# A change to a kernel

A Trainium2 kernel in raw Bass. Each change is traced through the code before it is run; then its result is given, and at the end why.

## The inputs

From the reference program:

~~~python
D_MODEL = 1024
BATCH = 1
SEQ = 512
DEPTH = 2
DEC_BATCH = 8
DEC_SEQ = 4
PAST_LEN = 2048
PAGE_SIZE = 128
N_EVEN = (DEPTH + 1) // 2
N_ODD = DEPTH // 2
HEAD_DIM = 64
A_HEADS = 8
A_KV_HEADS = 2
A_GROUP = A_HEADS // A_KV_HEADS
A_Q_W = A_HEADS * HEAD_DIM
A_KV_W = A_KV_HEADS * HEAD_DIM
WINDOW = 128
N_BUCKETS = 32
MAX_DISTANCE = 128
SG_GROUPS = 4
SG_GROUP_DIM = 128
SG_WIDTH = SG_GROUPS * SG_GROUP_DIM
CHUNK = 128
IN_EVEN = A_Q_W + 2 * A_KV_W + 2 * SG_WIDTH
MIX_EVEN = A_Q_W + SG_WIDTH
C_WIDTH = 512
CONV_WIDTH = 3
MLA_HEADS = 8
NOPE_DIM = 64
ROPE_DIM = 32
V_DIM = 64
Q_LORA = 768
KV_LORA = 256
ROPE_THETA = 10000.0
MLA_BLOCK = 128
IN_ODD = 3 * C_WIDTH + Q_LORA + KV_LORA + ROPE_DIM
MIX_ODD = C_WIDTH + MLA_HEADS * V_DIM
D_FF = 2816
EPS = 1e-6
NEG = -1e30
kernel_name = 'hybrid_swa_sgu_conv_mla_decoder_step'
~~~

The reference program's inputs, by name, type and shape:

~~~text
x_prompt: float32 [1, 512, 1024]
x_sample: float32 [8, 4, 1024]
cache_swa_k: float32 [1, 8, 128, 2, 64]
cache_swa_v: float32 [1, 8, 128, 2, 64]
state_conv: float32 [1, 8, 2, 512]
cache_mla_ckv: float32 [1, 160, 128, 256]
cache_mla_kpe: float32 [1, 160, 128, 32]
page_table: int32 [8, 16]
rel_bias: float32 [32, 8]
ffn1_norm: float32 [2, 1024]
ffn1_w_gate: float32 [2, 1024, 2816]
ffn1_w_up: float32 [2, 1024, 2816]
ffn1_w_down: float32 [2, 2816, 1024]
mix_norm: float32 [2, 1024]
ffn2_norm: float32 [2, 1024]
ffn2_w_gate: float32 [2, 1024, 2816]
ffn2_w_up: float32 [2, 1024, 2816]
ffn2_w_down: float32 [2, 2816, 1024]
even_w_in: float32 [1, 1024, 1792]
even_w_out: float32 [1, 1024, 1024]
attn_sinks: float32 [1, 8]
sgu_ln_g: float32 [1, 512]
sgu_ln_b: float32 [1, 512]
sgu_w: float32 [1, 4, 128, 128]
sgu_b: float32 [1, 4, 128]
odd_w_in: float32 [1, 1024, 2592]
odd_w_out: float32 [1, 1024, 1024]
conv_w: float32 [1, 3, 512]
mla_q_norm: float32 [1, 768]
mla_w_uq: float32 [1, 768, 768]
mla_kv_norm: float32 [1, 256]
mla_w_uk: float32 [1, 256, 8, 64]
mla_w_uv: float32 [1, 256, 8, 64]
final_norm: float32 [1024]
~~~

## The kernel

This version passes the check below. Parts that the changes do not touch are left out, as marked.

~~~python
from contextlib import ExitStack
import numpy as np
import concourse.bass as bass
from concourse import mybir
F32 = mybir.dt.float32
F32R = mybir.dt.float32r
I32 = mybir.dt.int32
ACT = mybir.ActivationFunctionType
ALU = mybir.AluOpType
AX = mybir.AxisListType.X
P = 128
D = 1024
SEQ = 512
DB, DS = 8, 4
NS = DB * DS
T = SEQ + NS
# ... lines 17 to 24 left out
HEADS = 8
# ... lines 26 to 28 left out
BLOCKS = SEQ // WIN
SGW = 512
SGT = SGW // P
CT = 4
Q_LORA = 768
QT = Q_LORA // P
KV_LORA = 256
KT = KV_LORA // P
NOPE, ROPE, VD = 64, 32, 64
QK = NOPE + ROPE
# ... lines 39 to 50 left out
ODD_IN = 3 * CT + QT + KT + 1
# ... lines 52 to 62 left out
def sumsq_steps(norm):
    return DT * (norm + 1) if norm < 5 else DT * (norm + 1) + QT + KT
def decoder_step(nc, d):
    ctx = ExitStack()
    with ctx:
# ... lines 68 to 99 left out
        ident = place("ident", [P, P])
# ... lines 101 to 158 left out
        w_uk_t = put("w_uk_t", [NOPE, HEADS, KV_LORA])
# ... lines 160 to 165 left out
        ckv = put("ckv", [P, KT, T])
        kpe = put("kpe", [P, T])
        conv_z = put("conv_z", [P, CT, SEQ + 2])
        conv_zs = put("conv_zs", [P, CT, DB, DS + 2])
        w_uk = put("w_uk", [P, KT, HEADS * NOPE])
        w_uv = put("w_uv", [P, KT, HEADS * VD])
# ... lines 172 to 174 left out
        kv_gain = put("kv_gain", [P, KT])
# ... lines 176 to 178 left out
        qa_new = put("qa_new", [P, KT, DB, NS])
        o_lat = put("o_lat", [P, KT, HEADS, NS])
# ... lines 181 to 187 left out
        qf = put("qf", [P, HEADS, T])
        kf = put("kf", [P, HEADS, SEQ])
        put = region(region_e, end_cq)
        v_mla = put("v_mla", [P, BLOCKS, HEADS * VD])
# ... lines 192 to 194 left out
        put = region(conv_z.manual_sbuf_range[0], conv_z.manual_sbuf_range[0] + size([P, CT, SEQ + 2]))
        pages += [put(f"page{s}", [P, KV_LORA + ROPE]) for s in range(6, 13)]
        put = region(gate.manual_sbuf_range[0], ident.manual_sbuf_range[0])
# ... lines 198 to 207 left out
        ckv_new = at("ckv_new", [DS, DB, KV_LORA], F32, w_uk_t.manual_sbuf_range[0])
        p_st = [at(f"p_st{s}", [P, PAGES, NS], F32, t.manual_sbuf_range[0]) for s, t in enumerate((cos, sin))]
        y = at("y", [P, DT, T], F32, region_e)
        ps = ctx.enter_context(nc.psum_tensor("ps", [P, 8, 512], F32))
        ps_flat = ps[:].rearrange("p b c -> p (b c)")
# ... lines 213 to 219 left out
        acc_read = sem("acc_read")
# ... lines 221 to 248 left out
        mix_done = sem("mix_done")
# ... lines 250 to 275 left out
        q_done = sem("q_done")
        kpe_done = sem("kpe_done")
        kf_ready = sem("kf_ready")
        kf_done = sem("kf_done")
        vm_ready = sem("vm_ready")
        vm_done = sem("vm_done")
        mla_scored = sem("mla_scored")
        mla_max = sem("mla_max")
        mla_exp = sem("mla_exp")
        mla_prob = sem("mla_prob")
        mla_turned = sem("mla_turned")
        mla_copied = sem("mla_copied")
        mla_out = sem("mla_out")
        qa_ready = sem("qa_ready")
        qa_done = sem("qa_done")
        new_turned = sem("new_turned")
        new_copied = sem("new_copied")
# ... lines 293 to 314 left out
        def swa_units(n):
            return sum(2 * len(swa_halves(b)) for b in range(n))
        FFNS = ((START["f0"], 0, 0), (START["f1"], 1, 2), (START["f2"], 2, 3), (START["f3"], 3, 5))
        S_EVEN, S_ODD = START["even"], START["odd"]
        EVEN_OUT, ODD_UQ = S_EVEN + EVEN_IN, S_ODD + ODD_IN
        ODD_OUT = ODD_UQ + HEADS
        LAST_G, LAST_U = S_EVEN + SGT, S_EVEN + 2 * SGT
        CQ0, CKV0, KPE = S_ODD + 3 * CT, S_ODD + 3 * CT + QT, S_ODD + 3 * CT + QT + KT
        EVEN_PIECES = BLOCKS + SGT + 1
        ODD_PIECES = CT + HEADS + 1
        SGU_PIECE, SWA_PIECE, SWA_S_PIECE = 0, SGT, SGT + BLOCKS
        CONV_PIECE, MLA_PIECE, MLA_S_PIECE = EVEN_PIECES, EVEN_PIECES + CT, EVEN_PIECES + CT + HEADS
        TURN_ORDER = [(j, i) for j in range(BLOCKS) for i in range(j, BLOCKS)]
        BY_LENGTH = list(reversed(range(BLOCKS)))
        EVEN_LOADS = 16 * (1 + 4 + 7 + 4)
        ODD_LOADS = 16 * (8 + CT)
        def panel_cols(n):
            return PANEL_K[n] * (QK if ODD_UQ <= n < ODD_OUT else P)
        def load_pages(eng, u):
            if u == 0 or u == 2:
                eng.wait_ge(table_landed, 16)
                eng.wait_ge(q_done, HEADS)
                eng.wait_ge(stored_conv, 32)
            if u in (EARLY_UNITS, EARLY_UNITS + 1):
                eng.wait_ge(qa_ready, 1)
                eng.wait_ge(qa_done, 1)
            if u >= UNIT_SLOTS:
                eng.wait_ge(values_done, (u - UNIT_SLOTS) * UNIT // PAGES + 1)
            for g in range(UNIT * u, UNIT * (u + 1)):
                page = eng.value_load(table[0:1, g:g + 1], min_val=0, max_val=N_POOL - 1)
                eng.dma_start(pages[g % len(pages)][:], d["page_pool"][bass.ds(page, 1)].rearrange("a p c -> (a p) c"))\
                   .then_inc(pages_landed[u % UNIT_SLOTS], 16)
        block = ctx.enter_context(nc.Block())
        @block.sync
        def _(sp):
            def load_panel(n, slot, cols, src, first=False):
                if not first:
                    sp.wait_ge(w_lo_done, n - 1)
                sp.dma_start(raw[slot][:, 0:cols], src).then_inc(raw_landed[slot], 16)
            def load_ffn(start, gu, down, layer, first=False):
                for c in range(CHUNKS):
                    n0 = start + c * (2 * FT + DT)
                    i0 = 0
                    if first and c == 0:
                        for s in range(2):
                            load_panel(n0 + s, s, DT * P, gu[layer, 0, s], first=True)
                        i0 = 1
                    with sp.Fori(i0, FT) as i:
                        for s in range(2):
# ... lines 364 to 380 left out
            load_matrix(ODD_OUT, d["odd_out"], 0, 2)
# ... lines 382 to 384 left out
            load_matrix(ODD_OUT, d["odd_out"], 2)
# ... lines 386 to 395 left out
        def _(pe):
            def panel(n, slot, rhs_hi, rhs_lo, k, wait_input=None, m=P):
                pe.wait_ge(w_lo_done, n + 1)
                if not (isinstance(n, int) and n < 2):
                    pe.wait_ge(acc_read, n - 1)
# ... lines 401 to 437 left out
            def mixer_out(start, pieces):
                pe.wait_ge(mix_done, pieces)
# ... lines 440 to 444 left out
            def turn_g(tt):
# ... lines 446 to 451 left out
                for g in range(SGT):
                    last = pe.transpose(ps[0:rows, 4 + tt % 4, g * P:(g + 1) * P], pre[:, g, tt * P:tt * P + rows], ident[:])
# ... lines 454 to 469 left out
            def turn_v():
                pe.wait_ge(acc_read, EVEN_OUT)
                pe.wait_ge(mix_ready, SGU_PIECE + SGT)
                for n in range(BLOCKS):
                    pe.transpose(ps[:, 4, n * P:(n + 1) * P], pre[:, 13, n * P:(n + 1) * P], ident[:])
                for b in range(DB):
                    last = pe.transpose(ps[0:DS, 5 + b // 4, (b % 4) * P:(b % 4 + 1) * P],
                                        pre[:, 13, SEQ + b * DS:SEQ + (b + 1) * DS], ident[:])
                last.then_inc(v_turned, 1)
            def swa_score(n):
                if n == 0:
                    pe.wait_ge(acc_read, EVEN_OUT)
                k0 = swa_halves(n)[0]
                for h in range(HEADS):
# ... lines 484 to 486 left out
                    last = pe.matmul(ps_flat[:, h * 2 * WIN + k0 * WIN:(h + 1) * 2 * WIN],
# ... lines 488 to 491 left out
            def swa_values(n):
# ... lines 493 to 495 left out
                for kv in range(2):
                    pe.wait_ge(swa_prob, 2 * n + kv + 1)
                    for j in swa_halves(n):
                        if u >= 3:
                            pe.wait_ge(swa_copied, u - 2)
                        for hh in range(GROUP):
                            last = pe.transpose(ps[:, 4 + u % 3, hh * WIN:(hh + 1) * WIN],
                                                prob[n % 2][:, kv * GROUP + hh, j * WIN:(j + 1) * WIN], ident[:])
                        last.then_inc(swa_turned, 1)
                        u += 1
                if n:
                    pe.wait_ge(mix_done, SWA_PIECE + n)
# ... lines 508 to 515 left out
            def swa_sample_score():
# ... lines 517 to 519 left out
                for b in range(DB):
                    r = NS * (b % 4)
                    pe.matmul(ps[r:r + NS, b // 4, 0:WIN], q_bd[:, b, :], k_cache[:, b, :], start=True, stop=True)
                    last = pe.matmul(ps[r:r + NS, b // 4, WIN:WIN + DS], q_bd[:, b, :],
                                     pre[:, 12, SEQ + b * DS:SEQ + (b + 1) * DS], start=True, stop=True)
                last.then_inc(swa_scored, 1)
            def swa_sample_values():
                pe.wait_ge(swa_prob, 2 * BLOCKS + 1)
                pe.wait_ge(swa_copied, swa_units(BLOCKS))
                for g in range(2):
                    pe.transpose(ps[:, 4, g * P:(g + 1) * P], prob_s[:, g, 0:WIN], ident[:])
                    last = pe.transpose(ps[0:DS, 5, g * P:(g + 1) * P], prob_s[:, g, WIN:WIN + DS], ident[:])
                last.then_inc(swa_turned, 1)
                pe.wait_ge(swa_copied, swa_units(BLOCKS) + 2)
                pe.wait_ge(mix_done, SWA_PIECE + BLOCKS)
# ... lines 535 to 545 left out
                    n = S_EVEN + t
                    panel(n, n % 2, hx_hi, hx_lo, DT, split_input if t == 0 else None)
                    if t == 0:
                        stats(sumsq_steps(1))
                        pe.wait_ge(even_landed, EVEN_LOADS)
                    if SGT + 1 <= t <= SGT + 5:
                        turn_g(t - SGT - 1)
                swa_score(0)
                for g in range(SGT):
                    gate_matmul(g)
                turn_v()
                for n in range(BLOCKS):
                    if n + 1 < BLOCKS:
                        swa_score(n + 1)
                    else:
                        swa_sample_score()
                    swa_values(n)
                swa_sample_values()
                mixer_out(EVEN_OUT, EVEN_PIECES)
            def rotate(src, h):
                for a in range(2):
# ... lines 567 to 586 stand in the diff
                if h == 0:
                    pe.wait_ge(kf_done, HEADS + 1)
                    pe.wait_ge(q_done, HEADS)
                for k, i in enumerate(BY_LENGTH):
                    if h:
                        pe.wait_ge(mla_exp, BLOCKS * (h - 1) + k + 1)
                    pe.matmul(ps[:, i, 0:(i + 1) * P], qf[0:QK, h, i * P:(i + 1) * P], kf[0:QK, h, 0:(i + 1) * P],
                              start=True, stop=True).then_inc(mla_scored, 1)
            def mla_turn(h):
                if h:
                    pe.wait_ge(mla_copied, 3 * h)
                else:
                    pe.wait_ge(vm_done, BLOCKS)
                for k, i in enumerate(BY_LENGTH):
                    pe.wait_ge(mla_prob, BLOCKS * h + k + 1)
                    for j in range(i + 1):
                        s = TURN_ORDER.index((j, i))
                        last = pe.transpose(ps[:, 4 + s // 4, (s % 4) * P:(s % 4 + 1) * P], p_mla[:, i * (i + 1) // 2 + j, :], ident[:])
                last.then_inc(mla_turned, 1)
            def mla_values(h):
                if h >= 2:
                    pe.wait_ge(mix_done, MLA_PIECE + h - 1)
                r = VD * (h % 2)
                for j in range(BLOCKS):
                    s = TURN_ORDER.index((j, j))
                    pe.wait_ge(mla_copied, 3 * h + (s + BLOCKS - j - 1) // 4 + 1)
                    last = pe.matmul(ps[r:r + VD, 7, j * P:SEQ], v_mla[:, j, h * VD:(h + 1) * VD], p_mla_t[:, s:s + BLOCKS - j, :],
# ... lines 614 to 620 stand in the diff
                        pe.matmul(ps[0:QK, 4, (j * HEADS + h) * NS:(j * HEADS + h + 1) * NS], w_uk_t[:, h, j * QK:(j + 1) * QK], q_h,
                                  start=True, stop=True)
                    pe.matmul(ps[0:NOPE, 5, h * NS:(h + 1) * NS], w_uk_t[:, h, 2 * QK:KV_LORA], q_h, start=True, stop=True)
                    for c in range(KT):
# ... lines 625 to 645 stand in the diff
                    last = pe.transpose(ps[0:QK, 4 + g % 2, j * PAGE:(j + 1) * PAGE], pages[g % len(pages)][:, j * QK:(j + 1) * QK], ident[:])
                last.then_inc(page_turned, 1)
            def score_page(g):
                b, p = g // PAGES, g % PAGES
                r = NS * (b % 4)
                pe.wait_ge(keys_copied[g % 2], g // 2 + 1)
                if g == 0:
                    pe.wait_ge(mla_exp, BLOCKS * HEADS)
                if p == 0 and b >= 4:
                    pe.wait_ge(s_exp, b - 3)
                for j in range(3):
                    last = pe.matmul(ps_flat[r:r + NS, p * PAGE:(p + 1) * PAGE], qa[0:QK, j, b, :], keys_t[g % KT_SLOTS][:, j, :],
                                     start=(j == 0), stop=(j == 2))
# ... lines 659 to 664 stand in the diff
                for c in range(KT):
                    pe.matmul(new, qa_new[:, c, b, :], ckv[:, c, SEQ + b * DS:SEQ + (b + 1) * DS], start=(c == 0), stop=False)
                pe.matmul(new, qa[NOPE:QK, 2, b, :], kpe[NOPE:QK, SEQ + b * DS:SEQ + (b + 1) * DS], start=False, stop=True)\
                  .then_inc(s_new_ready, 1)
            def turn_probs(b):
                r = NS * (b % 4)
                pe.wait_ge(s_exp, b + 1)
                if b:
                    pe.wait_ge(s_copied, b)
                    pe.wait_ge(o_tok_done, b)
                if b == 5:
                    pe.wait_ge(o_lat_done, 1)
                one = ident[r:r + NS, r:r + NS]
                for p in range(PAGES):
                    pe.transpose(ps[:, 6, p * NS:(p + 1) * NS], p_s[r:r + NS, p * PAGE:(p + 1) * PAGE], one)
                pe.transpose(ps[0:DS, 7, KV_LORA + NS:KV_LORA + 2 * NS], p_s[r:r + NS, PAGES * PAGE:PAGES * PAGE + DS], one)\
                  .then_inc(s_turned, 1)
            def page_values(b):
                r = NS * (b % 4)
                pe.wait_ge(s_copied, b + 1)
                out = ps[r:r + NS, 7, 0:KV_LORA]
                for p in range(PAGES):
                    pe.matmul(out, p_st[b % 2][:, p, :], pages[(b * PAGES + p) % len(pages)][:, 0:KV_LORA], start=(p == 0), stop=False)
                pe.matmul(out, p_st2[:, b % 2, :], ckv_new[:, b, :], start=False, stop=True).then_inc(values_done, 1)
            def turn_latents(g):
                pe.wait_ge(o_tok_done, 4 * g + 4)
                for c in range(KT):
                    last = pe.transpose(ps[:, 6, c * P:(c + 1) * P], o_tok[:, c * P:(c + 1) * P], ident[:])
                last.then_inc(o_turned, 1)
            def sample():
                for b in range(DB + 1):
                    for p in range(PAGES):
                        g = b * PAGES + p
                        if b < DB:
# ... lines 699 to 704 stand in the diff
                            turn_probs(b - 1)
                        if b and p == AT_VALUES:
                            page_values(b - 1)
                        if b == 5 and p == 0:
                            turn_latents(0)
                turn_latents(1)
            def sample_out():
                pe.wait_ge(o_lat_done, 2)
                for h in range(HEADS):
                    r = VD * (h % 2)
                    for c in range(KT):
                        last = pe.matmul(ps[r:r + VD, 4, (h // 2) * NS:(h // 2 + 1) * NS], w_uv[:, c, h * VD:(h + 1) * VD], o_lat[:, c, h, :],
                                         start=(c == 0), stop=(c == KT - 1))
                last.then_inc(s_out, 1)
            def odd():
                def split_input(t):
                    pe.wait_ge(hx_done, 4 * DT + t + 1)
                for t in range(ODD_IN):
                    n = S_ODD + t
                    panel(n, n % 2, hx_hi, hx_lo, DT, split_input if t == 0 else None)
                    if t == 0:
                        stats(sumsq_steps(4))
                    if n == CKV0 + 1:
                        pe.wait_ge(rms_done, stat(4))
                        stats(DT * 5 + QT)
                for h in range(HEADS):
                    n = ODD_UQ + h
                    def split_cq(t):
                        pe.wait_ge(cq_done, t + 1)
                    panel(n, n % 2, cq_hi, cq_lo, QT, split_cq if h == 0 else None, m=QK)
                    if h == 0:
                        pe.wait_ge(rms_done, stat(4) + 1)
                        stats(DT * 5 + QT + KT)
                        pe.wait_ge(spare_landed, 48)
                        pe.wait_ge(acc_read, KPE + 1)
                        rotate(kpe, 0)
                    else:
                        pe.wait_ge(acc_read, n)
                        if h == 1:
                            pe.wait_ge(kpe_done, 1)
                        else:
# ... lines 746 to 758 stand in the diff
                    mla_turn(h)
# ... lines 760 to 767 stand in the diff
            by_distance()
            pe.wait_ge(consts_landed, CONSTS)
            ffn(*FFNS[0])
            even()
            ffn(*FFNS[1])
            ffn(*FFNS[2])
            odd()
            ffn(*FFNS[3])
            stats(sumsq_steps(6))
        @block.scalar
        def _(act):
            def split_hi(n, slot, cols):
                act.wait_ge(raw_landed[slot], 8 * (n - slot) + 16)
                if not (isinstance(n, int) and n < 2):
                    act.wait_ge(panel_done, n - 1)
                act.activation(w_hi[slot][:, 0:cols], raw[slot][:, 0:cols], ACT.Copy).then_inc(w_hi_done, 1)
            def split_next(n):
                if n + 2 < N_PANELS:
                    split_hi(n + 2, n % 2, panel_cols(n + 2))
            def root(k, terms):
# ... lines 788 to 792 left out
            def input_hi(norm, m):
                act.activation(tile_of(hx_hi, m), tile_of(x, m), ACT.Copy, scale=gains[:, norm, bass.ds(m, 1)])\
                   .then_inc(hx_hi_done, 1)
            def ffn(start, f, norm):
                for c in range(CHUNKS):
                    n0 = start + c * (2 * FT + DT)
                    h0 = (f * CHUNKS + c) * FT
                    def tile(i, cols):
                        split_hi(n0 + 2 * i + 2, n0 % 2, cols)
                        act.wait_ge(acc_read, n0 + 2 * i + 1)
# ... lines 803 to 805 left out
                        act.activation(tile_of(hid_hi, i), prod[:], ACT.Copy).then_inc(hid_hi_done, 1)
# ... lines 807 to 812 left out
                    def final_input(m):
                        if c == CHUNKS - 1 and norm + 1 < N_NORMS - 1:
                            act.wait_ge(acc_read, n1 + m + 1)
# ... lines 816 to 823 left out
            def mixer_out(start, norm):
                for m in range(DT):
                    split_next(start + m)
                    act.wait_ge(acc_read, start + m + 1)
                    input_hi(norm + 1, m)
            def mix_upper(out, src, ready, count):
                act.wait_ge(ready, count)
                act.activation(out, src, ACT.Copy).then_inc(mix_hi_done, 1)
# ... lines 832 to 840 left out
            def swa_copies(n):
# ... lines 842 to 844 left out
                for kv in range(2):
                    for j in swa_halves(n):
                        act.wait_ge(swa_turned, u + 1)
                        act.activation(prob_t[:, j, kv * GROUP:(kv + 1) * GROUP, :].rearrange("p h q -> p (h q)"), ps[:, 4 + u % 3, :], ACT.Copy)\
# ... lines 849 to 853 left out
            def even():
                for t in range(EVEN_IN):
# ... lines 856 to 859 left out
                    if t < 2 * SGT:
                        act.wait_ge(acc_read, n + 1)
# ... lines 862 to 870 left out
                act.activation(v_tok[:].rearrange("p n c -> p (n c)"), ps[:, 4, :], ACT.Copy).then_inc(v_tok_done, 1)
                act.activation(v_new[:].rearrange("p (a b) c -> p a (b c)", a=2), ps[0:DS, 5:7, :], ACT.Copy).then_inc(v_tok_done, 1)
# ... lines 873 to 883 left out
                act.activation(prob_st[:].rearrange("p g r -> p (g r)"), ps[:, 4, 0:2 * P], ACT.Copy).then_inc(swa_copied, 1)
                act.activation(prob_st2[:].rearrange("p g r -> p (g r)"), ps[0:DS, 5, 0:2 * P], ACT.Copy).then_inc(swa_copied, 1)
                act.wait_ge(swa_out, BLOCKS + 1)
                for kv in range(2):
                    r = kv * HD
                    last = act.activation(mix_hi[r:r + HD, 0:GROUP, SEQ:T].rearrange("p h (b t) -> p b h t", b=DB),
                                          ps[r:r + HD, 7, 0:DB * NS].rearrange("p (b g h t) -> p b g h t", b=DB, g=2, h=GROUP)[:, :, kv],
                                          ACT.Copy)
                last.then_inc(mix_hi_done, 1)
                mixer_out(EVEN_OUT, 1)
            def odd():
                for t in range(ODD_IN):
                    n = S_ODD + t
                    if t == 0:
                        root(stat(4), D)
                    split_next(n)
                    if t < 3 * CT and t % 3 == 2:
                        mix_upper(mix_hi[:, t // 3, :], prod[:], mix_ready, SGT + t // 3 + 1)
                    if CQ0 <= n < CKV0:
                        c = n - CQ0
                        act.wait_ge(acc_read, n + 1)
                        act.activation(cq_hi[:, c, :], (prod if c % 2 else silu)[:], ACT.Copy, scale=q_gain[:, c:c + 1]).then_inc(cq_hi_done, 1)
                    if n == KPE:
                        root(stat(4) + 1, Q_LORA)
                for h in range(HEADS):
                    split_next(ODD_UQ + h)
                    if h == 0:
                        root(stat(4) + 2, KV_LORA)
                    if h == 1:
                        act.wait_ge(kpe_done, 1)
                        for hh in range(HEADS):
# ... lines 915 to 925 stand in the diff
                        s = i * (i + 1) // 2
                        act.activation(p_mla[:, s:s + i + 1, :].rearrange("p j k -> p (j k)"), ps[:, i, 0:(i + 1) * P], ACT.Exp,
                                       bias=nmx[:, i:i + 1], scale=MLA_SCALE, accum_out=sm[:, i:i + 1]).then_inc(mla_exp, 1)
                values_of(0)
                values_of(1)
                exps(0)
                values_of(2)
                values_of(3)
                for h in range(HEADS):
                    act.wait_ge(mla_turned, h + 1)
                    if h:
                        act.wait_ge(mla_out, h)
                    for c in range(3):
                        n = min(4, len(TURN_ORDER) - 4 * c)
                        act.activation(p_mla_t[:, 4 * c:4 * c + n, :].rearrange("p s q -> p (s q)"), ps[:, 4 + c, 0:n * P], ACT.Copy)\
                           .then_inc(mla_copied, 1)
                    if h + 1 < HEADS:
# ... lines 943 to 950 stand in the diff
                        g = b * PAGES + p
                        if b < DB and p % 2:
                            act.wait_ge(page_turned, g + 1)
                            if g >= KT_SLOTS:
# ... lines 955 to 960 stand in the diff
                            q = (p - AT_EXP) // 2
                            act.activation(p_s[r:r + NS, q * 4 * PAGE:(q + 1) * 4 * PAGE], ps[r:r + NS, q, :], ACT.Exp,
                                           bias=nmx[r:r + NS, 3:4], scale=MLA_SCALE, accum_out=sm[r:r + NS, q:q + 1])
                        if b and p == AT_EXP + 6:
                            act.activation(p_s[r:r + NS, PAGES * PAGE:PAGES * PAGE + DS], s_new[r:r + NS, :], ACT.Exp,
                                           bias=nmx[r:r + NS, 3:4], scale=MLA_SCALE, accum_out=sm[r:r + NS, 4:5]).then_inc(s_exp, 1)
                        if b and p == AT_TURNED:
                            act.wait_ge(s_turned, b)
                            if b >= 3:
                                act.wait_ge(values_done, b - 2)
                            act.activation(p_st2[:, (b - 1) % 2, :], ps[0:DS, 7, KV_LORA + NS:KV_LORA + 2 * NS], ACT.Copy)
                            act.activation(p_st[(b - 1) % 2][:].rearrange("p j r -> p (j r)"), ps[:, 6, :], ACT.Copy).then_inc(s_copied, 1)
                mix_upper(mix_hi[:, CT:2 * CT, SEQ:T], ps[:, 4, 0:CT * NS].rearrange("p (h t) -> p h t", h=CT), s_out, 1)
                mixer_out(ODD_OUT, 4)
            act.wait_ge(consts_landed, CONSTS)
            act.wait_ge(x_landed, 16)
            for t in range(DT):
                input_hi(0, t)
            split_hi(0, 0, DT * P)
            split_hi(1, 1, DT * P)
            ffn(*FFNS[0])
# ... lines 982 to 988 left out
        def _(dve):
# ... lines 990 to 1005 left out
            def scaled(n, out, by, rows=P):
                dve.wait_ge(panel_done, n + 1)
                dve.tensor_tensor(halves(out), acc_of(n % 2, rows), halves(by), ALU.mult).then_inc(acc_read, 1)
# ... lines 1009 to 1012 left out
            def add_to_x(n, slot, m, factor):
                dve.wait_ge(panel_done, n + 1)
                xm = halves(tile_of(x, m))
                dve.scalar_tensor_tensor(out=xm, in0=acc_of(slot), scalar=factor, in1=xm, op0=ALU.mult, op1=ALU.add)\
                   .then_inc(acc_read, 1)
            def mix_lower(piece, out, src, hi):
                dve.wait_ge(mix_hi_done, piece + 1)
                dve.tensor_tensor(out, src, hi.bitcast(F32), ALU.subtract).then_inc(mix_done, 1)
            def ffn(start, f, norm):
                for c in range(CHUNKS):
                    n0 = start + c * (2 * FT + DT)
                    h0 = (f * CHUNKS + c) * FT
                    def tile(i, cols):
                        dve.wait_ge(panel_done, n0 + 2 * i + 1)
                        dve.tensor_tensor(halves(gate[:]), acc_of(n0 % 2), halves(rinv[:]), ALU.mult).then_inc(acc_read, 1)
                        split_lo(n0 + 2 * i + 2, n0 % 2, cols)
                        dve.wait_ge(panel_done, n0 + 2 * i + 2)
                        dve.tensor_tensor(halves(up[:]), acc_of((n0 + 1) % 2), halves(rinv[:]), ALU.mult).then_inc(acc_read, 1)
                        dve.wait_ge(silu_done, h0 + i + 1)
                        dve.wait_ge(acc_read, n0 + 2 * i + 2)
# ... lines 1033 to 1076 left out
            def gated(g):
                out = (up if g % 2 else prod)
                dve.wait_ge(gate_sum, g + 1)
                if g >= 2:
                    dve.wait_ge(mix_done, SGU_PIECE + g - 1)
                b0 = 4 + 2 * (g % 2)
                dve.tensor_tensor(out[:, 0:SEQ], ps[:, b0, :], pre[:, SGT + g, 0:SEQ], ALU.mult)
                dve.tensor_tensor(out[:, SEQ:T], ps[:, b0 + 1, 0:NS], pre[:, SGT + g, SEQ:T], ALU.mult).then_inc(mix_ready, 1)
            def gated_lower(g):
                mix_lower(SGU_PIECE + g, mix_lo[:, GROUP + g, :], (up if g % 2 else prod)[:], mix_hi[:, GROUP + g, :])
            def swa_softmax_in(n):
# ... lines 1088 to 1090 left out
                for kv in range(2):
                    four = slice(kv * GROUP, (kv + 1) * GROUP)
                    dve.wait_ge(swa_scored, 2 * n + kv + 1)
                    scores = ps_flat[:, 0:HEADS * 2 * WIN].rearrange("p (h k) -> p h k", h=HEADS)
# ... lines 1095 to 1134 left out
            def even():
                for t in range(EVEN_IN):
# ... lines 1137 to 1152 left out
                    if t == SGT + 8:
                        dve.wait_ge(acc_read, n + 1)
                        for kv in range(2):
                            r = kv * HD
                            last = dve.tensor_copy(
                                q_bd[r:r + HD, :, kv * GROUP * DS:(kv + 1) * GROUP * DS].rearrange("p b (h t) -> p b h t", h=GROUP),
                                pre[r:r + HD, 8:12, SEQ:T].rearrange("p h (b t) -> p b h t", b=DB))
# ... lines 1160 to 1179 left out
                for kv in range(2):
# ... lines 1181 to 1183 left out
                    last = dve.tensor_tensor(mix_lo[r:r + HD, 0:GROUP, SEQ:T].rearrange("p h (b t) -> p b h t", b=DB),
                                             ps[r:r + HD, 7, 0:DB * NS].rearrange("p (b g h t) -> p b g h t", b=DB, g=2, h=GROUP)[:, :, kv],
                                             mix_hi[r:r + HD, 0:GROUP, SEQ:T].bitcast(F32).rearrange("p h (b t) -> p b h t", b=DB), ALU.subtract)
                last.then_inc(mix_done, 1)
                mixer_out(EVEN_OUT, 1)
            def convolve(t):
                zs = conv_zs[:, t]
                out = prod[:, 0:SEQ]
                out_s = prod[:, SEQ:T].rearrange("p (b s) -> p b s", b=DB)
                link(dve.tensor_scalar(out, conv_z[:, t, 0:SEQ], conv_w[:, 0, t:t + 1], None, ALU.mult))
                link(dve.tensor_scalar(out_s, zs[:, :, 0:DS], conv_w[:, 0, t:t + 1], None, ALU.mult))
                for j in range(1, 3):
                    link(dve.scalar_tensor_tensor(out=out, in0=conv_z[:, t, j:j + SEQ], scalar=conv_w[:, j, t:t + 1], in1=out,
# ... lines 1197 to 1200 left out
            def rope(t2d, count):
                r = slice(NOPE, QK)
# ... lines 1203 to 1210 left out
            def mla_maxima(h):
                masked, found = {}, {}
                for k in range(BLOCKS + 2):
                    if k < BLOCKS:
                        i = BY_LENGTH[k]
                        diag = ps[:, i, i * P:(i + 1) * P]
                        dve.wait_ge(mla_scored, BLOCKS * h + k + 1)
                        masked[k] = mark(dve.tensor_tensor(diag, diag, causal[:], ALU.add))
                    if 1 <= k <= BLOCKS:
                        i = BY_LENGTH[k - 1]
                        dve.wait_ge(step, masked[k - 1])
                        found[k - 1] = mark(dve.tensor_reduce(mx[:, i:i + 1], ps[:, i, 0:(i + 1) * P], AX, ALU.max))
                    if k >= 2:
                        i = BY_LENGTH[k - 2]
                        dve.wait_ge(step, found[k - 2])
                        dve.tensor_scalar(nmx[:, i:i + 1], mx[:, i:i + 1], -MLA_SCALE, None, ALU.mult).then_inc(mla_max, 1)
            def mla_normalise(h):
                inverse = {}
                for k in range(BLOCKS + 1):
                    if k < BLOCKS:
                        i = BY_LENGTH[k]
                        dve.wait_ge(mla_exp, BLOCKS * h + k + 1)
                        inverse[k] = mark(dve.reciprocal(rs[:, i:i + 1], sm[:, i:i + 1]))
                    if k:
                        i = BY_LENGTH[k - 1]
                        p = p_mla[:, i * (i + 1) // 2:(i + 1) * (i + 2) // 2, :].rearrange("p j k -> p (j k)")
                        dve.wait_ge(step, inverse[k - 1])
                        dve.tensor_scalar(p, p, rs[:, i:i + 1], None, ALU.mult).then_inc(mla_prob, 1)
            def mla_lower(h):
                r = VD * (h % 2)
                mix_lower(MLA_PIECE + h, mix_lo[r:r + VD, CT + h // 2, 0:SEQ], ps[r:r + VD, 7, :], mix_hi[r:r + VD, CT + h // 2, 0:SEQ])
# ... lines 1242 to 1259 left out
            def sample_latents(g):
                dve.wait_ge(o_turned, g + 1)
                for c in range(KT):
# ... lines 1263 to 1284 left out
            def odd():
                for t in range(ODD_IN):
# ... lines 1287 to 1291 left out
                    if t < 3 * CT:
                        scaled(n, (gate, up, silu)[t % 3][:], rinv[:])
                        split_next(n)
                        dve.wait_ge(acc_read, n + 1)
                        if t % 3 == 1:
                            link(dve.tensor_tensor(conv_z[:, t // 3, 2:SEQ + 2], gate[:, 0:SEQ], up[:, 0:SEQ], ALU.mult))
                            link(dve.tensor_tensor(conv_zs[:, t // 3, :, 2:DS + 2], gate[:, SEQ:T].rearrange("p (b s) -> p b s", b=DB),
                                                   up[:, SEQ:T].rearrange("p (b s) -> p b s", b=DB), ALU.mult))
# ... lines 1300 to 1302 left out
                    elif n < CKV0:
# ... lines 1304 to 1310 left out
                        dve.wait_ge(acc_read, n + 1)
                        dve.scalar_tensor_tensor(out=cq_lo[:, c, :], in0=buf[:], scalar=q_gain[:, c:c + 1], in1=cq_hi[:, c, :].bitcast(F32),
                                                 op0=ALU.mult, op1=ALU.subtract).then_inc(cq_done, 1)
                    else:
                        scaled(n, kpe[:] if n == KPE else ckv[:, n - CKV0, :], rinv[:])
                        split_next(n)
                invert(stat(4) + 1, gate)
                for h in range(HEADS):
                    n = ODD_UQ + h
                    dve.wait_ge(panel_done, n + 1)
                    dve.tensor_tensor(halves(qf[0:QK, h, :]), acc_of(n % 2, QK), halves(gate[0:QK, :]), ALU.mult).then_inc(acc_read, 1)
                    split_next(n)
                    if h == 0:
                        invert(stat(4) + 2, up)
                        for c in range(KT):
                            dve.wait_ge(square_done, 5 * DT + QT + KT)
                            dve.scalar_tensor_tensor(out=ckv[:, c, :], in0=ckv[:, c, :], scalar=kv_gain[:, c:c + 1], in1=up[:],
                                                     op0=ALU.mult, op1=ALU.mult).then_inc(ckv_done, 1)
                        dve.wait_ge(spare_landed, 48)
                        rope(kpe[NOPE:QK, :], 1).then_inc(kpe_done, 1)
                    else:
# ... lines 1332 to 1343 stand in the diff
                    src = ps[0:rows, 4, j * HEADS * NS:(j + 1) * HEADS * NS] if j < 2 else ps[0:rows, 5, 0:HEADS * NS]
                    dve.tensor_copy(qa[0:rows, j].rearrange("p b (h t) -> p b h t", h=HEADS), src.rearrange("p (h b t) -> p b h t", h=HEADS, b=DB))
                for c in range(KT):
                    dve.tensor_copy(qa_new[:, c].rearrange("p b (h t) -> p b h t", h=HEADS),
# ... lines 1348 to 1353 stand in the diff
            dve.wait_ge(dist_ready, 1)
            dve.tensor_copy(by_dist[:], ps[0:HEADS, 7, 0:3 * WIN]).then_inc(dist_copied, 1)
            dve.wait_ge(consts_landed, CONSTS)
            for t in range(DT):
                input_lo(0, t)
            split_lo(0, 0, DT * P)
            split_lo(1, 1, DT * P)
            ffn(*FFNS[0])
            even()
            ffn(*FFNS[1])
            ffn(*FFNS[2])
            odd()
            ffn(*FFNS[3])
            invert(stat(6))
            for t in range(DT):
                dve.scalar_tensor_tensor(out=y[:, t, :], in0=x[:, t, :], scalar=gains[:, N_NORMS - 1, t:t + 1], in1=rinv[:],
                                         op0=ALU.mult, op1=ALU.mult).then_inc(y_done, 1)
        @block.gpsimd
        def _(pool):
            def add_square(k, src, first):
                pool.tensor_tensor(sumsq[:] if first else square[:], src, src, ALU.mult).then_inc(square_done, 1)
# ... lines 1375 to 1379 left out
            def x_squares(k0, n1):
                pool.wait_ge(acc_read, n1 + 1)
                add_square(k0, x[:, 0, :], True)
                with pool.Fori(1, DT) as m:
                    pool.wait_ge(acc_read, n1 + m + 1)
# ... lines 1385 to 1390 left out
            for t, name in ((ident, "ident"), (ones, "ones"), (gains, "gains"), (eps, "eps")):
# ... lines 1392 to 1421 left out
            pool.wait_ge(acc_read, EVEN_OUT)
            for name, t, c0, c1 in (("o_kp", 12, SEQ - WIN, SEQ), ("o_vp", 13, SEQ - WIN, SEQ), ("o_ks", 12, SEQ, T), ("o_vs", 13, SEQ, T)):
# ... lines 1424 to 1427 left out
            pool.wait_ge(mix_done, EVEN_PIECES)
            pool.wait_ge(stored_even, 16 * 5)
            for t, name in ((w_uk, "w_uk"), (w_uv, "w_uv"), (perm, "perm"), (conv_w, "conv_w"), (q_gain, "q_gain"), (kv_gain, "kv_gain"),
# ... lines 1431 to 1440 left out
            for c in range(QT):
                k = 5 * DT + c
                pool.wait_ge(acc_read, CQ0 + c + 1)
# ... lines 1444 to 1446 left out
            for c in range(KT):
                k = 5 * DT + QT + c
                pool.wait_ge(acc_read, CKV0 + c + 1)
# ... lines 1450 to 1453 left out
                add_square(k, ckv[:, c, :], c == 0)
            pool.dma_start(d["o_convp"], conv_z[:, :, SEQ:SEQ + 2]).then_inc(stored_conv, 16)
            pool.dma_start(d["o_convs"], conv_zs[:, :, :, DS:DS + 2]).then_inc(stored_conv, 16)
            pool.wait_ge(ckv_done, KT)
            pool.dma_start(d["o_ckv"], ckv[:]).then_inc(stored_odd, 16)
            pool.wait_ge(kpe_done, 1)
            pool.dma_start(d["o_kpe"], kpe[NOPE:QK, :]).then_inc(stored_odd, 16)
# ... lines 1461 to 1463 left out
            x_squares(6 * DT, ODD_OUT)
            x_squares(7 * DT, ffn_end(START["f3"]))
def rope_tables():
    half = ROPE // 2
    pos = np.concatenate([np.arange(SEQ), np.tile(PAGES * PAGE + np.arange(DS), DB)]).astype(np.float32)
    inv = np.exp(np.float32(-np.log(10000.0)) * np.arange(half, dtype=np.float32) / np.float32(half)).astype(np.float32)
# ... lines 1470 to 1472 left out
    for i in range(half):
        swap[half + i, i] = -1.0
        swap[i, half + i] = 1.0
    return cos, sin, swap
def constants():
    c = {"ident": np.eye(P, dtype=np.float32), "ones": np.ones((P, P), np.float32), "eps": np.full((P, 1), EPS, np.float32)}
# ... lines 1479 to 1486 left out
    pad = lambda a: np.concatenate([np.zeros((NOPE, a.shape[1]), np.float32), a, np.zeros((P - QK, a.shape[1]), np.float32)])
# ... lines 1488 to 1501 left out
def layout(i):
    a = constants()
    tok = np.concatenate([i["x_prompt"].reshape(SEQ, D), i["x_sample"].reshape(NS, D)], 0)
# ... lines 1505 to 1544 left out
    a["w_uk"] = uk.reshape(KT, P, HEADS * NOPE).transpose(1, 0, 2)
    a["w_uv"] = uv.reshape(KT, P, HEADS * VD).transpose(1, 0, 2)
# ... lines 1547 to 1552 left out
OUTPUTS = {"o_y": (P, DT, T), "o_kp": (P, WIN), "o_vp": (P, WIN), "o_ks": (P, NS), "o_vs": (P, NS), "o_kc": (DB, WIN - DS, P),
           "o_vc": (DB, WIN - DS, P), "o_sgu": (NS, SGW), "o_convp": (P, CT, 2), "o_convs": (P, CT, DB, 2), "o_ckv": (P, KT, T),
           "o_kpe": (ROPE, T)}
def results(o):
# ... lines 1557 to 1561 left out
    ckv = o["o_ckv"].transpose(2, 1, 0).reshape(T, KV_LORA)
    kpe = o["o_kpe"].T
    return (y[:SEQ].reshape(1, SEQ, D), y[SEQ:].reshape(DB, DS, D),
# ... lines 1565 to 1569 left out
            ckv[:SEQ].reshape(1, 1, SEQ, KV_LORA), kpe[:SEQ].reshape(1, 1, SEQ, ROPE),
            ckv[SEQ:].reshape(1, DB, DS, KV_LORA), kpe[SEQ:].reshape(1, DB, DS, ROPE))
# ... lines 1572 to 1582 left out
~~~

## The check

Each version is built for the chip and then run in the instruction-level simulator with its race detector on. The run must end, and the outputs must be finite and agree with the reference within bounds. A version can fail by a data race, a semaphore race, a deadlock, NaN or inf, wrong values, a read of memory that it has not written, or a refusal by the build. The simulator fills memory that was never written with NaN and refuses most reads of bytes that still belong to an earlier tile.

## Change 1, to the kernel above

~~~diff
--- before.py
+++ after.py
@@ -567,20 +567,20 @@
                     last = pe.matmul(ps[NOPE:QK, 6 + a, 0:TH], perm[NOPE:QK, :], src[NOPE:QK, a * TH:(a + 1) * TH],
                                      start=True, stop=True)
                 last.then_inc(rotated, 1)
-            def nope_keys(h):
-                if h >= 2:
-                    pe.wait_ge(kf_done, h)
+            def nope_keys(p):
+                if p >= 2:
+                    pe.wait_ge(kf_done, 2 * p - 1)
                 for c in range(KT):
-                    last = pe.matmul(ps[0:NOPE, 4 + h % 2, :], w_uk[:, c, h * NOPE:(h + 1) * NOPE], ckv[:, c, 0:SEQ],
+                    last = pe.matmul(ps[:, 4 + p % 2, :], w_uk[:, c, p * P:(p + 1) * P], ckv[:, c, 0:SEQ],
                                      start=(c == 0), stop=(c == KT - 1))
                 last.then_inc(kf_ready, 1)
             def mla_values_of(j):
-                if j == 0:
-                    pe.wait_ge(q_done, HEADS)
+                if j == 1:
+                    pe.wait_ge(qa_done, 1)
                 if j >= 2:
                     pe.wait_ge(vm_done, j - 1)
                 for c in range(KT):
-                    last = pe.matmul(ps[:, 6 + j % 2, :], ckv[:, c, j * P:(j + 1) * P], w_uv[:, c, :],
+                    last = pe.matmul(ps[:, 7 - j % 2, :], ckv[:, c, j * P:(j + 1) * P], w_uv[:, c, :],
                                      start=(c == 0), stop=(c == KT - 1))
                 last.then_inc(vm_ready, 1)
             def mla_score(h):
@@ -614,7 +614,8 @@
                                      start=(j == 0), stop=(j == BLOCKS - 1))
                 last.then_inc(mla_out, 1)
             def absorb():
-                pe.wait_ge(mla_copied, 3 * HEADS)
+                pe.wait_ge(kf_done, HEADS + 1)
+                pe.wait_ge(q_done, HEADS)
                 for h in range(HEADS):
                     q_h = qf[0:NOPE, h, SEQ:T]
                     for j in range(2):
@@ -625,21 +626,23 @@
                         last = pe.matmul(ps[:, 6, (c * HEADS + h) * NS:(c * HEADS + h + 1) * NS], w_uk_t[:, h, c * P:(c + 1) * P], q_h,
                                          start=True, stop=True)
                 last.then_inc(qa_ready, 1)
-            def turn_new():
-                pe.wait_ge(qa_done, 1)
-                pe.wait_ge(mix_done, MLA_PIECE + HEADS)
-                for b in range(DB):
-                    for c in range(KT):
-                        s = b * KT + c
-                        last = pe.transpose(ps[0:DS, 4 + s // 4, (s % 4) * P:(s % 4 + 1) * P],
-                                            ckv[:, c, SEQ + b * DS:SEQ + (b + 1) * DS], ident[:])
+            def turn_new(half):
+                if half == 0:
+                    pe.wait_ge(mla_copied, 3 * HEADS)
+                    pe.wait_ge(mix_done, MLA_PIECE + HEADS)
+                else:
+                    pe.wait_ge(new_copied, 1)
+                for s in range(4 * KT):
+                    b, c = 4 * half + s // KT, s % KT
+                    last = pe.transpose(ps[0:DS, 6 + s // 4, (s % 4) * P:(s % 4 + 1) * P],
+                                        ckv[:, c, SEQ + b * DS:SEQ + (b + 1) * DS], ident[:])
                 last.then_inc(new_turned, 1)
             def turn_page(g):
                 u = g // UNIT
                 if g % UNIT == 0:
                     pe.wait_ge(pages_landed[u % UNIT_SLOTS], 16 * UNIT * (u // UNIT_SLOTS + 1))
                 if g < 2:
-                    pe.wait_ge(new_copied, 1)
+                    pe.wait_ge(mla_copied, 3 * HEADS)
                 else:
                     pe.wait_ge(keys_copied[g % 2], g // 2)
                 for j in range(3):
@@ -659,6 +662,8 @@
                 last.then_inc(page_scored, 1)
             def score_new(b):
                 r = NS * (b % 4)
+                if b == 0:
+                    pe.wait_ge(new_copied, 2)
                 if b >= 4:
                     pe.wait_ge(o_tok_done, b - 3)
                 new = ps[r:r + NS, 7, KV_LORA:KV_LORA + DS]
@@ -699,6 +704,8 @@
                             turn_page(g)
                         if 2 <= g < DB * PAGES + 2:
                             score_page(g - 2)
+                        if b == 0 and p == 6:
+                            turn_new(1)
                         if b and p == 1:
                             score_new(b - 1)
                         if b and p == AT_TURN:
@@ -746,13 +753,15 @@
                             pe.wait_ge(q_done, h - 1)
                         rotate(qf[:, h - 1, :], h)
                 pe.wait_ge(ckv_done, KT)
-                for h in range(HEADS):
-                    nope_keys(h)
-                    if h == 3:
-                        pe.wait_ge(acc_read, ODD_OUT)
-                        pe.wait_ge(q_done, HEADS - 1)
-                        rotate(qf[:, HEADS - 1, :], HEADS)
+                nope_keys(0)
+                nope_keys(1)
+                pe.wait_ge(acc_read, ODD_OUT)
+                pe.wait_ge(q_done, HEADS - 1)
+                rotate(qf[:, HEADS - 1, :], HEADS)
+                nope_keys(2)
+                nope_keys(3)
                 mla_score(0)
+                absorb()
                 for j in range(BLOCKS):
                     mla_values_of(j)
                 for h in range(HEADS):
@@ -760,8 +769,7 @@
                     if h + 1 < HEADS:
                         mla_score(h + 1)
                     mla_values(h)
-                absorb()
-                turn_new()
+                turn_new(0)
                 sample()
                 sample_out()
                 mixer_out(ODD_OUT, EVEN_PIECES + ODD_PIECES)
@@ -915,11 +923,12 @@
                             last = act.activation(kf[NOPE:QK, hh, :], kpe[NOPE:QK, 0:SEQ], ACT.Copy)
                         last.then_inc(kf_done, 1)
                 for h in range(HEADS):
-                    act.wait_ge(kf_ready, h + 1)
-                    act.activation(kf[0:NOPE, h, :], ps[0:NOPE, 4 + h % 2, :], ACT.Copy).then_inc(kf_done, 1)
+                    act.wait_ge(kf_ready, h // 2 + 1)
+                    r = NOPE * (h % 2)
+                    act.activation(kf[0:NOPE, h, :], ps[r:r + NOPE, 4 + h // 2 % 2, :], ACT.Copy).then_inc(kf_done, 1)
                 def values_of(j):
                     act.wait_ge(vm_ready, j + 1)
-                    act.activation(v_mla[:, j, :], ps[:, 6 + j % 2, :], ACT.Copy).then_inc(vm_done, 1)
+                    act.activation(v_mla[:, j, :], ps[:, 7 - j % 2, :], ACT.Copy).then_inc(vm_done, 1)
                 def exps(h):
                     for k, i in enumerate(BY_LENGTH):
                         act.wait_ge(mla_max, BLOCKS * h + k + 1)
@@ -943,8 +952,11 @@
                         exps(h + 1)
                     r = VD * (h % 2)
                     mix_upper(mix_hi[r:r + VD, CT + h // 2, 0:SEQ], ps[r:r + VD, 7, :], mla_out, h + 1)
-                act.wait_ge(new_turned, 1)
-                act.activation(ckv_new[:].rearrange("p b c -> p (b c)"), ps_flat[0:DS, 4 * 512:8 * 512], ACT.Copy).then_inc(new_copied, 1)
+                def copy_new(half):
+                    act.wait_ge(new_turned, half + 1)
+                    act.activation(ckv_new[:, 4 * half:4 * half + 4, :].rearrange("p b c -> p (b c)"), ps_flat[0:DS, 6 * 512:8 * 512], ACT.Copy)\
+                       .then_inc(new_copied, 1)
+                copy_new(0)
                 for b in range(DB + 1):
                     r = NS * ((b - 1) % 4)
                     for p in range(PAGES):
@@ -955,6 +967,8 @@
                                 act.wait_ge(page_scored, g - KT_SLOTS + 1)
                             act.activation(keys_t[g % KT_SLOTS][:].rearrange("p j k -> p (j k)"), ps[0:QK, 5, 0:3 * PAGE], ACT.Copy)\
                                .then_inc(keys_copied[1], 1)
+                        if b == 0 and p == 7:
+                            copy_new(1)
                         if b and p == AT_EXP:
                             act.wait_ge(s_max, b)
                         if b and AT_EXP <= p < AT_EXP + 8 and p % 2 == 0:
@@ -1332,12 +1346,6 @@
                         rope(qf[NOPE:QK, h - 1, :], h + 1).then_inc(q_done, 1)
                 rope(qf[NOPE:QK, HEADS - 1, :], HEADS + 1).then_inc(q_done, 1)
                 mla_maxima(0)
-                mla_normalise(0)
-                for h in range(HEADS):
-                    if h + 1 < HEADS:
-                        mla_maxima(h + 1)
-                        mla_normalise(h + 1)
-                    mla_lower(h)
                 dve.wait_ge(qa_ready, 1)
                 for j in range(3):
                     rows = QK if j < 2 else NOPE
@@ -1348,6 +1356,12 @@
                                     ps[:, 6, c * HEADS * NS:(c + 1) * HEADS * NS].rearrange("p (h b t) -> p b h t", h=HEADS, b=DB))
                 dve.tensor_copy(qa[NOPE:QK, 2].rearrange("p b (h t) -> p b h t", h=HEADS),
                                 qf[NOPE:QK, :, SEQ:T].rearrange("p h (b t) -> p b h t", b=DB)).then_inc(qa_done, 1)
+                mla_normalise(0)
+                for h in range(HEADS):
+                    if h + 1 < HEADS:
+                        mla_maxima(h + 1)
+                        mla_normalise(h + 1)
+                    mla_lower(h)
                 sample()
                 mix_lower(MLA_S_PIECE, mix_lo[:, CT:2 * CT, SEQ:T], ps[:, 4, 0:CT * NS].rearrange("p (h t) -> p h t", h=CT), mix_hi[:, CT:2 * CT, SEQ:T])
                 mixer_out(ODD_OUT, 4)
~~~

### Trace

1. The hunks, in order.
 - PE `nope_keys(p)`: head pairs, 128 output rows, banks 4/5, `kf_done`.
 - PE `mla_values_of`: bank `7 - j % 2`, with a `qa_done` wait at j=1.
 - PE `absorb`: waits `kf_done`, `q_done` instead of `mla_copied`; banks 4, 5, 6.
 - PE `turn_new(half)`: banks 6, 7, `new_turned`/`new_copied` now 2.
 - PE `turn_page`: g<2 waits `mla_copied`.
 - PE `score_new`: waits `new_copied` 2. `sample` calls `turn_new(1)` at b=0, p=6.
 - PE `odd`: `absorb` moves before the heads; the last `rotate` sits between pairs.
 - ACT: `kf` copies from rows r:r+64, `values_of` banks, `copy_new` in two halves.
 - DVE: the `qa`/`qa_new` copies move between `mla_maxima(0)` and `mla_normalise(0)`.
 - Not altered: `load_pages`, which waits on `qa_ready` and `qa_done`.

2. `nope_keys`. For p=0 the weights are `w_uk[:, c, 0:128]`, heads 0 and 1; the output is 128x512 in bank 4. p=3 takes columns 384:512, bank 5. ACT head h waits `kf_ready` h//2+1 and reads rows 64*(h%2), bank 4 + h//2%2: heads 0,1 bank 4; 2,3 bank 5; 4,5 bank 4; 6,7 bank 5. Does the reuse wait suffice? `kf_done` gets 1 from the rope rows, then 1 per head. p=2 waits 3 (heads 0,1 copied); p=3 waits 5 (heads 2,3 copied). Exact. The source starts at partition 64 and the destination at 0, both quadrant starts; the Trainium skill states no equal-partition rule for a ScalarE copy. 512 fp32 columns fill one bank, within the matmul limit.

3. The last `rotate`. It waits `acc_read` ODD_OUT and `q_done` 7, then writes banks 6/7. Nothing between pairs touches those banks. DVE answers with `q_done` 8 without needing `kf`. No cycle.

4. `absorb` banks. `kf_done` HEADS+1 = 9 covers ACT's reads of banks 4/5; `q_done` 8 covers DVE's rope reads of banks 6/7. Scores for head 0 are in banks 0..3. Bank 4 columns reach (1*8+7+1)*32 = 512, bank 5 reaches 256, bank 6 reaches 512. Clean.

5. Values. j=0 writes bank 7, free by `q_done` 8. j=1 writes bank 6 after `qa_done` 1, so DVE has finished reading banks 4, 5 and 6. j=2 writes bank 7 after `vm_done` 1, j=3 bank 6 after `vm_done` 2. ACT reads 7, 6, 7, 6. `mla_turn(0)` waits `vm_done` 4, so banks 4..6 are free; bank 7's last ACT read is also below that count.

6. Can ACT and DVE deadlock here? ACT `values_of(1)` needs `vm_ready` 2, which needs `qa_done`, which needs DVE past `mla_maxima(0)`. That needs only `mla_scored` 1..4, which PE issues before `absorb`. DVE does not wait on `mla_exp` until `mla_normalise(0)`. No cycle. DVE's read of `qf[NOPE:QK, :, SEQ:T]` follows a wait on `qa_ready`, behind PE's wait on `q_done` 8, so its own earlier rope writes are semaphore-ordered.

7. `turn_new(0)`: `mla_copied` 24 frees bank 6, `mix_done` MLA_PIECE+8 frees bank 7. s=0 is batch 0, c=0; s=7 is batch 3, c=1, bank 7, columns 384:512. `copy_new(0)` moves 1024 columns into `ckv_new[:, 0:4]`. `ckv_new` lies on `w_uk_t`, 8192 bytes each; PE's last read of `w_uk_t` is in `absorb`, before `new_turned`. Half 1 waits `new_copied` 1 and writes batches 4..7. It is issued at b=0, p=6; ACT reaches p=7 after `page_turned` 8. PE's page 7 needs `keys_copied[1]` 3 (pages 1, 3, 5), already issued by ACT. No cycle. `score_new(0)` at b=1 waits `new_copied` 2 before writing bank 7; `turn_probs` and `page_values` follow it on PE.

8. `turn_page` g=0,1: banks 4/5 last held the head-7 transposes; `mla_copied` 24 covers them. `score_page(0)` keeps `mla_exp` 32 for banks 0..3, and `qa` is ordered by PE's `qa_done` wait at j=1.

9. Who else rests on `qa_ready` and `qa_done`? `load_pages` has, for `EARLY_UNITS` and the next unit, `eng.wait_ge(qa_ready, 1)` and `eng.wait_ge(qa_done, 1)`, and then `dma_start(pages[...])`. Before the change `qa_ready` followed `mla_copied` 24 and, in PE order, `mla_values(7)`; so it meant that scores, transposes and values of all eight heads were over. After it, `qa_ready` fires right after `mla_score(0)`, and `qa_done` before any normalising. Heads 1..7 still read `qf[0:QK, h, ...]`, `kf`, `p_mla`, `p_mla_t` and `v_mla`.

10. Does this matter for the memory under those pages? Units 0 and 2 wait `q_done` 8 and `stored_conv` 32, the release of `conv_z` and of buffers used up to the last q head. A later unit needing more must lie on memory live past `q_done`. `w_uk_t` (8*256*4 = 8192 bytes) is wholly taken by `ckv_new`. `w_uk` would be released by `kf_done`, not by a DVE copy. What `qa_done` releases beyond `qa_ready` is DVE's read of `qf` and of PSUM. So the two waits fit pages on `qf`/`kf` or other attention buffers. The placement of the later pages is in left-out lines (198 to 207 among others), so this is an inference from the waits.

11. Would something else hold the DMA back? The wait on `values_done` applies only from u >= `UNIT_SLOTS`. The units before it have no wait on `mla_exp`, `mla_copied` or `mix_done`. If the pages lie on `qf`, head 5's `pe.matmul(..., qf[0:QK, h, ...], kf[...])` and the page DMA are unordered. The Trainium skill's DMA page says that any semaphore wait happens on the issuing sequencer before dispatch, so PE's progress alone gives nothing to a page DMA whose issuer has not waited for it.

12. A second unseen placement: `qa` is now written while `p_mla`, `kf` and `v_mla` are live. `qa_new` comes from a `put` beside `w_uk`, but the printed lines do not show where `qa` lies.

13. Weighing. PSUM banks, semaphore counts and queue order all close. The one thing left open is that `qa_ready`/`qa_done` lost their meaning of "attention is over" while `load_pages` still uses them as the release of the later page slots. The forecast is a data race between a page load and reads of the attention buffers, with the doubt that the slots' placement is unprinted. If it passes, the riskiest new access is the `absorb` write of bank 6, closed by `pe.wait_ge(q_done, HEADS)`.

Verdict before the run: it fails with a data race (chance of passing: 39 in 100).

### Result

The version failed with a data race.

~~~text
RaceCondition: Single-core race (core 0)
READ(kf_137) without proper synchronization with prior op WRITE(page44_193) that updates pages_landed11 to 16, but this READ only waited on pages_landed11 >= 0. The prior op is SDMA packets on SWDGE queue 0 (qPoolDynamic) engines 0,1,2,3,4,5,6,7,8,9,10,11,12,13,14,15 (#62 on engine 0).
Prior Instruction I-15123 :  PL DMACopy out=[dt.float32@page44_193_set:[[288, 128], [1, 288]], R64[Pool_bcreg0_lo:Pool_bcreg0_hi]] in=[dt.float32@page_pool_set:R[Pool_tmp_15121][[288, 128], [1, 288]], R64[Pool_bcreg0_lo:Pool_bcreg0_hi]] queue=qPoolDynamic mode=Copy oob_is_err=True cce_op=AluOpType.bypass single_packet=False ant_dge_precooked=False  update:S[pages_landed11]+=16
Current Instruction I-7776 :  PE Matmult wait:S[mla_exp]>=1 out=[dt.float32@ps_set+1536:[[4096, 128], [1, 512]]] in=[dt.float32@kf_137_set+512:[[4096, 96], [1, 512]], dt.float32@qf_136_set+928:[[4352, 96], [1, 128]]] start_tensor_calc=True stop_tensor_calc=True tile_size=(128, 128) tile_position=(0, 0)  update:S[mla_scored]++1
~~~

## Trying a fix

Step 9 found it. The Pool write of `page44_193` overlaps `kf_137`, from which head 1's matmul (offset 512, into `ps_set+1536`) reads while waiting only on `mla_exp`. The page wait must cover all eight heads; `mix_done` at `MLA_PIECE + HEADS` does.

~~~diff
--- before.py
+++ after.py
@@ -337,6 +337,5 @@
                 eng.wait_ge(stored_conv, 32)
             if u in (EARLY_UNITS, EARLY_UNITS + 1):
-                eng.wait_ge(qa_ready, 1)
-                eng.wait_ge(qa_done, 1)
+                eng.wait_ge(mix_done, MLA_PIECE + HEADS)
             if u >= UNIT_SLOTS:
                 eng.wait_ge(values_done, (u - UNIT_SLOTS) * UNIT // PAGES + 1)
~~~

The awaited increment is `mla_lower(7)`, behind `mla_out` 8 and hence every attention read by PE; DVE's `qa` copies precede it in queue order. The one later increment, of the sample piece, follows it on DVE, so the count is safe. Attention needs none of these pages, so no cycle appears. The remaining risk is a second overlap, such as the unprinted placement of `qa`, now written early. Chance of passing: 84 in 100.

The patched version passed the check.

The run confirms the order that the patch gives; it was not run on a chip. The patch cures the fault but orders more than `kf` needs: `mla_scored` at `BLOCKS * HEADS` already follows its last read. What else lies under the pages that this wait releases is in left-out lines. "Attention needs none of these pages" holds for prompt attention only: the sample's `page_values` reads pages, after `turn_new(0)` has met the same wait.

## Why change 1 failed

The rule comes from the code: a wait that releases memory must follow the last use of the overlaid bytes. Before the change, PE issued `absorb` after every head, behind `mla_copied` 3 * HEADS, so both waits in `load_pages` implied that all 32 score matmuls were over. A chip could be harmed too: the Trainium skill's overview calls unsynchronised access to the same memory a real hazard. Wrong output on a chip was not run.

The trace in hindsight. The forecast was right, and step 9 decided it. Steps 10 and 11 placed the pages on `qf`/`kf` by inference, since the placement lines are left out; the message settles it for `kf`. Step 12's doubt about where `qa` lies drew no report in the patched version, which keeps the early `qa` copies.

To carry over. When a block that increments a semaphore is moved earlier, find every wait on that semaphore on every engine and check that it still follows the last use of any memory it releases.
